# A change to a kernel

A Trainium2 kernel in Tile. Each change is traced through the code before it is run; then its result is given, and at the end why.

## The inputs

From the reference program:

~~~python
D_MODEL = 1024
BATCH = 1
SEQ = 512
DEPTH = 1
DEC_BATCH = 8
DEC_SEQ = 4
PAST_LEN = 4096
PAGE_SIZE = 128
HEAD_A = 64
D_A = D_MODEL
N_HEADS_A = D_A // HEAD_A
D_DECAY_LORA = max(32, round(1.8 * D_MODEL ** 0.5 / 32) * 32)
D_AAA_LORA = max(32, round(1.8 * D_MODEL ** 0.5 / 32) * 32)
D_GATE_LORA = max(32, round(0.6 * D_MODEL ** 0.8 / 32) * 32)
GN_EPS = 64e-5
D_B = D_MODEL
CHUNK = 128
N_GROUPS_B = 8
GROUP_B = D_B // N_GROUPS_B
D_FF = 4 * D_MODEL
D_PLE = 256
N_IN = 3 * D_A + 2 * D_B + 2 * D_MODEL
EPS = 1e-6
kernel_name = "rwkv7_chunk_gmlp_hybrid_step"
_drawn_inputs = setup_inputs
def setup_inputs(seed: int = 0) -> dict:
    key = jax.random.key(seed)
    ks = iter(jax.random.split(key, 40))
    nrm = lambda shape, s: s * jax.random.normal(next(ks), shape, jnp.float32)
    uni = lambda shape, lo, hi: jax.random.uniform(next(ks), shape, jnp.float32, lo, hi)
    L, D = DEPTH, D_MODEL
    return {
        "x_prompt": nrm((BATCH, SEQ, D), 1.0),
        "x_sample": nrm((DEC_BATCH, DEC_SEQ, D), 1.0),
        "state_wkv": nrm((L, DEC_BATCH, N_HEADS_A, HEAD_A, HEAD_A), 0.5),
        "state_shift": nrm((L, DEC_BATCH, D), 1.0),
        "p_prompt": nrm((L, BATCH, SEQ, D_PLE), 1.0),
        "p_sample": nrm((L, DEC_BATCH, DEC_SEQ, D_PLE), 1.0),
        "mix_pre_g": 1.0 + nrm((L, D), 0.05),
        "mix_post_g": 1.0 + nrm((L, D), 0.05),
        "ffn_pre_g": 1.0 + nrm((L, D), 0.05),
        "ffn_post_g": 1.0 + nrm((L, D), 0.05),
        "w_in": nrm((L, D, N_IN), D ** -0.5),
        "mu_rkv": uni((L, 3 * D_A), 0.0, 1.0),
        "mu_wag": uni((L, 3, D), 0.0, 1.0),
        "w0": uni((L, D_A), -3.0, 1.0),
        "w1": nrm((L, D, D_DECAY_LORA), D ** -0.5),
        "w2": nrm((L, D_DECAY_LORA, D_A), 0.1 * D_DECAY_LORA ** -0.5),
        "a0": nrm((L, D_A), 0.5),
        "a1": nrm((L, D, D_AAA_LORA), D ** -0.5),
        "a2": nrm((L, D_AAA_LORA, D_A), 0.3 * D_AAA_LORA ** -0.5),
        "g1": nrm((L, D, D_GATE_LORA), D ** -0.5),
        "g2": nrm((L, D_GATE_LORA, D_A), D_GATE_LORA ** -0.5),
        "k_k": 0.85 + nrm((L, D_A), 0.05),
        "k_a": 1.0 + nrm((L, D_A), 0.05),
        "r_k": nrm((L, N_HEADS_A, HEAD_A), 0.1),
        "lnx_g": 1.0 + nrm((L, D_A), 0.05),
        "lnx_b": nrm((L, D_A), 0.02),
        "vn_g": 1.0 + nrm((L, D_B), 0.05),
        "vn_b": nrm((L, D_B), 0.02),
        "w_s": nrm((L, N_GROUPS_B, CHUNK, CHUNK), 0.5 * CHUNK ** -0.5),
        "b_s": 1.0 + nrm((L, N_GROUPS_B, CHUNK), 0.1),
        "w_out": nrm((L, D, D), D ** -0.5),
        "w_up": nrm((L, D, D_FF), D ** -0.5),
        "w_down": nrm((L, D_FF, D), D_FF ** -0.5),
        "w_pe": nrm((L, D_PLE, D), D_PLE ** -0.5),
        "w_pg": nrm((L, D, D), D ** -0.5),
    }
def setup_inputs(seed=0):
    import zlib
    import numpy as np
    out = dict(_drawn_inputs(seed))
    spreads = {}
    factors = {'w1': 5.821, 'w2': 5.867, 'k_k': 3.183, 'lnx_b': 6.438, 'vn_b': 3.118}
    for name, (base, spread) in spreads.items():
        noise = np.random.default_rng([zlib.crc32(name.encode()), seed]).standard_normal(out[name].shape)
        drawn = base * np.exp(spread * noise) if base else spread * noise
        out[name] = __import__('jax').numpy.asarray(drawn.astype(out[name].dtype))
    for name, factor in factors.items():
        out[name] = (out[name] * factor).astype(out[name].dtype)
    return out
~~~

## The kernel

This version passes the check below. Parts that the changes do not touch are left out, as marked.

~~~python
import ml_dtypes
import numpy as np
import concourse.bass as bass
import concourse.bacc as bacc
import concourse.tile as tile
from concourse import mybir
from concourse.bass_utils import run_bass_kernel_spmd
F32 = mybir.dt.float32
I32 = mybir.dt.int32
F32R = mybir.dt.float32r
BF16 = mybir.dt.bfloat16
AF = mybir.ActivationFunctionType
ALU = mybir.AluOpType
PSUM = bass.MemoryType.PSUM
DRAM = bass.MemoryType.DRAM
D = 1024
KT = D // 128
NP = 512
NB, NS = 8, 4
TS = NB * NS
NT = TS + NP
NX = NB + NT
DFF = 4096
GATES = {2: (0,), 3: (1,), 4: (2,), 5: (3,), 6: (4,), 7: (5,), 8: (6, 7)}
KAPPA = float(0.5 * np.exp(-0.5))
_VEC = ["mu_r", "mu_k", "mu_v", "mu_w", "mu_a", "mu_g", "w0", "a0", "k_k", "k_a", "r_k",
        "lnx_g", "lnx_b", "vn_g", "vn_b", "mix_pre_g", "mix_post_g", "ffn_pre_g", "ffn_post_g"]
_CST = ["ident", "mask0", "mask1", "masks", "maskb", "ones"]
SA, SB = (0, 288), (288, 544)
XA, XB = (8, 296), (296, 552)
# ... lines 31 to 58 left out
def _tiles(w):
    k, n = w.shape
    return np.ascontiguousarray(w.reshape(k // 128, 128, n // 128, 128).transpose(2, 1, 0, 3))
# ... lines 62 to 75 left out
    a["win"] = _tiles(f["w_in"][0])
    w1, a1, g1 = f["w1"][0], f["a1"][0], f["g1"][0]
# ... lines 78 to 88 left out
    ws = f["w_s"][0]
# ... lines 90 to 93 left out
    bs = f["b_s"][0]
# ... lines 95 to 108 left out
_OUT = {"y": (KT, 128, NT), "wkvp": (8, 128, 64), "shift": (128, KT, 9), "wkvs": (8, 128, NB, 64), "cv": (TS, D)}
def _unlayout(r):
    y = r["y"].reshape(D, NT)
    ys = np.ascontiguousarray(y[:, :TS].reshape(D, NS, NB).transpose(2, 1, 0))
    yp = np.ascontiguousarray(y[:, TS:].T)[None]
    wp = np.ascontiguousarray(r["wkvp"].reshape(16, 64, 64).transpose(0, 2, 1))[None, None]
    sh = r["shift"].transpose(2, 1, 0).reshape(9, D)
    ws = np.ascontiguousarray(r["wkvs"].reshape(16, 64, NB, 64).transpose(2, 0, 3, 1))[None]
    cv = np.ascontiguousarray(r["cv"].reshape(NS, NB, D).transpose(1, 0, 2))[None]
    return (yp, ys, wp, np.ascontiguousarray(sh[8:9])[None], ws, np.ascontiguousarray(sh[:8])[None], cv)
def _program(tc, a, o):
    nc = tc.nc
    act, dve, pe, sp, gp = nc.scalar, nc.vector, nc.tensor, nc.sync, nc.gpsimd
    from contextlib import ExitStack
    top = ExitStack()
    cpool = top.enter_context(tc.tile_pool(name="cst", bufs=1))
    hlp = top.enter_context(tc.tile_pool(name="hl", bufs=2 * KT))
    wp = top.enter_context(tc.tile_pool(name="wts", bufs=2))
    ps = top.enter_context(tc.tile_pool(name="ps", bufs=1, space=PSUM))
    def pd(tag):
        return ps.tile([128, 512], F32, name="ps_" + tag, tag=tag, bufs={"d": 2, "s": 2}.get(tag, 1))
    cst = cpool.tile([128, len(_CST), 128], F32, name="cst")
    C = {n: cst[:, j, :] for j, n in enumerate(_CST)}
    vec = cpool.tile([128, len(_VEC), KT], F32, name="vec")
    act.dma_start(out=vec, in_=a["vec"])
    V = {n: vec[:, j, :] for j, n in enumerate(_VEC)}
    der = cpool.tile([128, 10, KT], F32, name="der")
    for j, (n, src, m, c) in enumerate([
            ("om_r", "mu_r", -1.0, 1.0), ("om_k", "mu_k", -1.0, 1.0), ("om_v", "mu_v", -1.0, 1.0),
            ("om_w", "mu_w", -1.0, 1.0), ("om_a", "mu_a", -1.0, 1.0), ("om_g", "mu_g", -1.0, 1.0),
            ("hka", "k_a", 0.5, 0.0), ("omhka", "k_a", -0.5, 1.0), ("w0h", "w0", 0.5, 0.0), ("a0h", "a0", 0.5, 0.0)]):
        V[n] = der[:, j, :]
        dve.tensor_scalar(out=V[n], in0=V[src], scalar1=m, scalar2=c, op0=ALU.mult, op1=ALU.add)
    scanm = cpool.tile([128, 520], BF16, name="scanm")
    act.dma_start(out=scanm, in_=a["scanm"])
    selt = cpool.tile([4, 128], F32R, name="selt")
    blk = cpool.tile([128, 128], F32R, name="blk")
    selw = cpool.tile([128, 2], F32R, name="selw")
# ... lines 147 to 149 left out
    eps = cpool.tile([128, 4], F32, name="eps")
    dve.memset(eps[:, 0:1], 1e-6)
    dve.memset(eps[:, 1:2], 64e-5)
    dve.memset(eps[:, 2:3], 0.0)
    def vcol(n, k):
        return V[n][:, k:k + 1]
    def wsplit(raw, tag, bufs):
        hi = wp.tile(list(raw.shape), F32R, name="w_hi", tag=tag + "hi", bufs=bufs)
        lo = wp.tile(list(raw.shape), F32R, name="w_lo", tag=tag + "lo", bufs=bufs)
        act.copy(out=hi, in_=raw)
        dve.tensor_tensor(out=lo, in0=raw, in1=hi, op=ALU.subtract)
        return hi, lo
    def wload(src, tag="w", kt=KT, bufs=4, scaled=(), k0=0):
        out = ([], [])
        for j in range(0, kt, 4):
            n = min(4, kt - j)
            raw = wp.tile([128, n, 128], F32, name="w_raw", tag=tag + "raw", bufs=2)
            sp.dma_start(out=raw, in_=src[:, j:j + n])
            for c0, c1, v in scaled:
                dve.tensor_tensor(out=raw[:, :, c0:c1], in0=raw[:, :, c0:c1],
                                  in1=V[v][:, k0 + j:k0 + j + n].unsqueeze(2).broadcast_to([128, n, c1 - c0]), op=ALU.mult)
            for q, t in enumerate(wsplit(raw, tag, bufs)):
                out[q].extend(t[:, i] for i in range(n))
        return out
    def dense(out, w, x, cols, ks=range(KT), k0=0, start=True, stop=True):
        ks = list(ks)
        for n, k in enumerate(ks):
            for j, (wi, xi) in enumerate(((0, 0), (0, 1), (1, 0))):
                pe.matmul(out, lhsT=w[wi][k - k0], rhs=x[xi][k][:, cols[0]:cols[1]],
                          start=start and n == 0 and j == 0, stop=stop and n == len(ks) - 1 and j == 2)
    def several(srcs, x, cols, done):
        tags = iter(("d", "d", "b", "s", "s", "m") if len(srcs) > 1 else ("d", "d"))
        p = [[pd(next(tags)) for _ in cols] for _ in srcs]
        for k0 in range(0, KT, 4):
            for src, halves in zip(srcs, p):
                w = wload(src[:, k0:k0 + 4], kt=4)
                for h, c in zip(halves, cols):
                    dense(h[:, 0:c[1] - c[0]], w, x, c, ks=range(k0, k0 + 4), k0=k0, start=k0 == 0, stop=k0 == 4)
        for j, halves in enumerate(p):
            done(j, halves)
    WIN = [(0, 32), (32, 160), (160, 288), (288, 416), (416, 544)]
    def spread(pool, st, tag):
        out = pool.tile([128, NT], F32, name="spread", tag=tag)
        for c0, c1 in (SA, SB):
            p = pd("s")
            for w, (w0, w1) in enumerate(WIN):
                if c0 <= w0 < c1:
                    n = w1 - w0
                    pe.matmul(p[:, w0 - c0:w1 - c0], lhsT=st[0:n, w:w + 1].broadcast_to([n, 128]), rhs=C["ident"][0:n, 0:n],
                              start=True, stop=True)
            act.copy(out=out[:, c0:c1], in_=p[:, 0:c1 - c0])
        return out
    def rsqrt(pool, x, shape, c1, op0, c2, op1, tag):
        y, s, t = (pool.tile(list(shape), F32, name=n, tag=tag + n) for n in ("rq_y", "rq_s", "rq_t"))
        dve.tensor_scalar(out=s, in0=x, scalar1=c1, scalar2=c2, op0=op0, op1=op1)
        dve.tensor_scalar(out=t.bitcast(I32), in0=s.bitcast(I32), scalar1=1, scalar2=None, op0=ALU.logical_shift_right)
        dve.tensor_scalar(out=y.bitcast(I32), in0=t.bitcast(I32), scalar1=-1.0, scalar2=float(0x5F3759DF), op0=ALU.mult,
                          op1=ALU.add)
        for _ in range(3):
            dve.tensor_tensor(out=t, in0=y, in1=y, op=ALU.mult)
            dve.scalar_tensor_tensor(out=t, in0=t, scalar=-0.5, in1=s, op0=ALU.mult, op1=ALU.mult)
            dve.scalar_tensor_tensor(out=y, in0=t, scalar=1.5, in1=y, op0=ALU.add, op1=ALU.mult)
        return y
    def chan_rstd(pool, sumsq, tag):
        p = pd("s")
        dve.memset(p[:, 0:5], 1.0)
        for w, (w0, w1) in enumerate(WIN):
            pe.matmul(p[0:w1 - w0, w:w + 1], lhsT=sumsq[:, w0:w1], rhs=C["ones"][:, 0:1], start=True, stop=True)
        r, s, t = (pool.tile([128, 5], F32, name=n, tag=tag + n) for n in ("cr_r", "cr_s", "cr_t"))
        act.activation(out=r, in_=p[:, 0:5], func=AF.Sqrt, scale=1.0 / D, bias=eps[:, 0:1])
        dve.tensor_scalar(out=s, in0=p[:, 0:5], scalar1=1.0 / D, scalar2=1e-6, op0=ALU.mult, op1=ALU.add)
        dve.reciprocal(out=r, in_=r)
        dve.tensor_tensor(out=t, in0=r, in1=r, op=ALU.mult)
        dve.scalar_tensor_tensor(out=t, in0=t, scalar=-0.5, in1=s, op0=ALU.mult, op1=ALU.mult)
        dve.scalar_tensor_tensor(out=r, in0=t, scalar=1.5, in1=r, op0=ALU.add, op1=ALU.mult)
        return spread(pool, r, tag + "b")
    xh = [hlp.tile([128, NX], F32R, name="xh", tag="hl") for _ in range(KT)]
    xl = [hlp.tile([128, NX], F32R, name="xl", tag="hl") for _ in range(KT)]
    X = (xh, xl)
    with tc.tile_pool(name="p0", bufs=1) as p0:
        xt = p0.tile([128, KT, NX], F32, name="xt")
        acc = p0.tile([128, NT], F32, name="acc0")
        for k in range(KT):
            sp.dma_start(out=xt[:, k], in_=a["xt"][:, k])
            if k == KT - 1:
                sp.dma_start(out=cst, in_=a["cst"])
            sq = acc if k == 0 else p0.tile([128, NT], F32, name="sq0", tag="sq0", bufs=3)
            act.activation(out=sq, in_=xt[:, k, 8:], func=AF.Square)
            if k:
                dve.tensor_tensor(out=acc, in0=acc, in1=sq, op=ALU.add)
        rb = chan_rstd(p0, acc, "r0")
        so = p0.tile([128, KT, 9], F32, name="so")
        for k in range(KT):
            act.copy(out=xh[k][:, 0:8], in_=xt[:, k, 0:8])
            dve.tensor_tensor(out=xl[k][:, 0:8], in0=xt[:, k, 0:8], in1=xh[k][:, 0:8], op=ALU.subtract)
            dve.scalar_tensor_tensor(out=xt[:, k, 8:], in0=xt[:, k, 8:], scalar=vcol("mix_pre_g", k), in1=rb,
                                     op0=ALU.mult, op1=ALU.mult)
            act.copy(out=xh[k][:, 8:], in_=xt[:, k, 8:])
            dve.tensor_tensor(out=xl[k][:, 8:], in0=xt[:, k, 8:], in1=xh[k][:, 8:], op=ALU.subtract)
        act.copy(out=so[:, :, 0:8], in_=xt[:, :, 32:40])
        act.copy(out=so[:, :, 8:9], in_=xt[:, :, NX - 1:NX])
        sp.dma_start(out=o["shift"], in_=so)
    def split_x():
        return [hlp.tile([128, NT], F32R, name="hh", tag="hl") for _ in range(2)]
    rest = ExitStack()
    lor = rest.enter_context(tc.tile_pool(name="lor", bufs=1))
    WH = lor.tile([128, NT], F32R, name="WH")
    AH = lor.tile([128, NT], F32R, name="AH")
    GH = [lor.tile([128, NT], F32R, name=f"GH{j}") for j in range(2)]
    GT = lor.tile([96, NT], F32R, name="GT")
    ew = rest.enter_context(tc.tile_pool(name="ew", bufs=1, reuse_waits="tile"))
    cha = rest.enter_context(tc.tile_pool(name="cha", bufs=1, reuse_waits="tile"))
    with tc.tile_pool(name="dr", bufs=1, space=DRAM) as dr:
        cmd = [dr.tile([128, NT], F32, name=f"cmd{j}") for j in range(KT)]
        ud = [dr.tile([128, NT], F32, name=f"ud{j}") for j in range(KT)]
        mxd = [dr.tile([128, NT], F32, name=f"mxd{j}") for j in range(KT)]
        HS = (slice(0, 64), slice(64, 128))
        c3 = lambda t: t[:, 32:544].rearrange("p (c t) -> p c t", t=64)
        c8 = lambda t: t.rearrange("p (c t) -> p c t", c=8)
        solved = [dr.tile([32, 32, 32], F32, name=f"solved{j}", bufs=1) for j in range(2)]
        def pair_tile(p, name, shape, n):
            pool, b = (cha, 1) if p % n == 0 else (chb, n - 1)
            return pool.tile(shape, F32, name=name, tag=name, bufs=b)
        def rkv(kind, p, pad=0):
            w = wload(a["win"][8 * "rkv".index(kind) + p])
            t = ew.tile([128, NT + pad], F32, name=kind, tag=kind, bufs=2 if kind == "k" else 1)
            pa, pb = pd("d"), pd("d")
            dense(pa[:, 0:296], w, X, (0, 296))
            dense(pb[:, 0:258], w, X, (294, 552))
            mu, om = vcol("mu_" + kind, p), vcol("om_" + kind, p)
            if pad:
                dve.memset(t[:, 0:pad], 0.0)
            u = t[:, pad:]
            act.activation(out=u[:, 0:288], in_=pa[:, 8:296], func=AF.Identity, scale=om)
            act.activation(out=u[:, 288:544], in_=pb[:, 2:258], func=AF.Identity, scale=om)
            for (c0, c1), src in (((0, 32), pa[:, 0:32]), ((33, 288), pa[:, 40:295]), ((288, 544), pb[:, 1:257])):
                dve.scalar_tensor_tensor(out=u[:, c0:c1], in0=src, scalar=mu, in1=u[:, c0:c1], op0=ALU.mult, op1=ALU.add)
            return t
        def head_sum(x, sel, m, ring, tag):
            out = []
            for c0, c1 in (SA, SB):
                n = c1 - c0
                hi = ew.tile([128, 288], F32R, name="hs_hi", tag=tag + "hs_hi", bufs=1)
                lo = ew.tile([128, 288], F32R, name="hs_lo", tag=tag + "hs_lo", bufs=1)
                act.copy(out=hi[:, 0:n], in_=x[:, c0:c1])
                dve.tensor_tensor(out=lo[:, 0:n], in0=x[:, c0:c1], in1=hi[:, 0:n], op=ALU.subtract)
                p_ = pd(ring)[0:m, 0:n]
                pe.matmul(p_, lhsT=sel, rhs=hi[:, 0:n], start=True, stop=False)
                pe.matmul(p_, lhsT=sel, rhs=lo[:, 0:n], start=False, stop=True)
                out.append(p_)
            return out
        def head_inverse(pool, sq, norm, tag, ring):
            rows = ew.tile([2, NT], F32, name="rows", tag="rows", bufs=1)
            for (c0, c1), p_ in zip((SA, SB), head_sum(sq, selw, 2, ring, tag)):
                act.copy(out=rows[:, c0:c1], in_=p_)
            st = pool.tile([64, 17], F32, name="st", tag=tag + "st", bufs=1)
            for h in range(2):
                gp.dma_start(out=st[32 * h:32 * h + 32], in_=rows[h:h + 1].rearrange("o (a b) -> o a b", b=17))
            y = rsqrt(pool, st, (64, 17), *norm, tag)
            q = pool.tile([64, 2, 17], F32R, name="q", tag=tag + "q", bufs=1)
            dve.tensor_copy(out=q[:, 0], in_=y)
            dve.tensor_tensor(out=q[:, 1], in0=y, in1=q[:, 0], op=ALU.subtract)
            inv = pool.tile([4, NT], F32R, name="inv", tag=tag + "inv", bufs=1)
            for j in range(2):
                for h in range(2):
                    gp.dma_start(out=inv[2 * j + h:2 * j + h + 1].rearrange("o (a b) -> o a b", b=17),
                                 in_=q[32 * h:32 * h + 32, j])
            return inv
        def head_spread(inv, ring):
            out = []
            for c0, c1 in (SA, SB):
                p_ = pd(ring)
                pe.matmul(p_[:, 0:c1 - c0], lhsT=selt, rhs=inv[:, c0:c1], start=True, stop=True)
                out.append(p_[:, 0:c1 - c0])
            return out
        def lora2(pool, p, s0):
            l2 = f"l2{s0}"
            raw = pool.tile([128, 2, 128], F32, name="l2raw", tag=l2 + "raw", bufs=1)
            sp.dma_start(out=raw, in_=a["lora2"][p, :, s0:s0 + 2])
            hi = pool.tile([128, 2, 128], F32R, name="l2hi", tag=l2 + "hi", bufs=1)
            lo = pool.tile([128, 2, 128], F32R, name="l2lo", tag=l2 + "lo", bufs=1)
            act.copy(out=hi, in_=raw)
            dve.tensor_tensor(out=lo, in0=raw, in1=hi, op=ALU.subtract)
            if s0 == 2:
                dve.tensor_tensor(out=hi[64:96, 1], in0=raw[64:96, 1], in1=hi[64:96, 1], op=ALU.subtract)
            return hi, lo
        S = [{} for _ in range(8)]
        def front(p):
# ... lines 338 to 340 left out
            sq = ew.tile([128, NT], F32, name="sq", tag="tmp", bufs=1)
# ... lines 342 to 345 left out
            ta = ew.tile([128, NT], F32, name="ta", tag="ta", bufs=1)
            F = ew.tile([128, 8, 65], F32, name="F", tag="F", bufs=1)
            Fp = pair_tile(p, "Fp", [128, 8, 1], 3)
            Ts = ew.tile([128, 40], F32, name="Ts", tag="Ts", bufs=2)
# ... lines 350 to 374 left out
            E = ew.tile([128, 8, 65], F32, name="E", tag="E", bufs=1)
            Es = ew.tile([128, 40], F32, name="Es", tag="Es", bufs=2)
            Fs = ew.tile([128, 40], F32, name="Fs", tag="Fs", bufs=2)
# ... lines 378 to 384 left out
            kk = ew.tile([128, NT], F32, name="kk", tag="kk", bufs=1)
# ... lines 386 to 389 left out
            KR = pair_tile(p, "KR", [128, 8, 2, 64], 3)
            KRs = ew.tile([128, 2, 32], F32, name="KRs", tag="KRs", bufs=2)
            BK = ew.tile([128, 8, 2, 64], F32, name="BK", tag="BK", bufs=1)
            BKs = ew.tile([128, 2, 32], F32, name="BKs", tag="BKs", bufs=2)
# ... lines 394 to 403 left out
            ks = ew.tile([128, NT], F32, name="ks", tag="tmp", bufs=1)
# ... lines 405 to 416 left out
            M = pair_tile(p, "M", [128, 8, 2, 128], 2)
# ... lines 418 to 427 left out
            Ms = ew.tile([64, 2, 64], F32, name="Ms", tag="Ms", bufs=2)
# ... lines 429 to 434 left out
            scr = dr.tile([32, 32, 32], F32, name="scr", tag="scr", bufs=2)
# ... lines 436 to 444 left out
            BKT = pair_tile(p, "BKT", [128, 8, 128], 2)
# ... lines 446 to 451 left out
            BKTs = ew.tile([64, 128], F32, name="BKTs", tag="BKTs", bufs=2)
# ... lines 453 to 458 left out
            ZV = pair_tile(p, "ZV", [128, 9, 128], 2)
            SV = ew.tile([64, 128], F32, name="SV", tag="SV", bufs=2)
# ... lines 461 to 473 left out
            sv = pair_tile(p, "sv", [128, NT], 3)
# ... lines 475 to 478 left out
        def samples(p):
            s = S[p]
            Y = s["Y"]
            SV, Ms, KRs = s["SV"], s["Ms"], s["KRs"]
            Z0 = ewb.tile([128, NB, 64], F32, name="Z0", tag="Z0", bufs=1)
# ... lines 484 to 494 left out
            XT = ewb.tile([128, 64], F32, name="XT", tag="XT", bufs=1)
# ... lines 496 to 498 left out
            Xm = ewb.tile([32, 128], F32, name="Xm", tag="Xm", bufs=1)
# ... lines 500 to 502 left out
            for it in range(3):
# ... lines 504 to 506 left out
                if it < 2:
                    y = ewb.tile([32, 128], F32, name="ysub", tag="ysub", bufs=2)
# ... lines 509 to 518 left out
            for r in HS:
                SX = ewb.tile([64, NB, 64], F32, name="SX", tag="SX", bufs=1)
# ... lines 521 to 526 left out
        def solve(p):
            s = S[p]
            M, scr, out = s["M"], s["scr"], solved[p % 2]
            Xi = ewb.tile([64, 16, 16], F32, name="Xi", tag="Xi", bufs=1)
# ... lines 531 to 533 left out
            tmp = ewb.tile([64, 64], F32, name="tmpi", tag="tmpi", bufs=1)
# ... lines 535 to 544 left out
            XD = ewb.tile([128, 8, 32], F32, name="XD", tag="XD", bufs=1)
# ... lines 546 to 548 left out
            TT = pair_tile(p, "TT", [128, 8, 64], 2)
            dve.memset(TT, 0.0)
            XN = ewb.tile([128, 8, 32], F32, name="XN", tag="XN", bufs=1)
            M2 = ewb.tile([128, 8, 32], F32, name="M2", tag="M2", bufs=1)
# ... lines 553 to 568 left out
            XN = ewb.tile([128, 8, 32], F32, name="XN2", tag="XN", bufs=1)
            M2 = ewb.tile([128, 8, 32], F32, name="M22", tag="M2", bufs=1)
# ... lines 571 to 595 left out
        def chain(p):
            s = S[p]
            M, ZV, KR, TT, F, Y = s["M"], s["ZV"], s["KR"], s["TT"], s["F"], s["Y"]
            for c in range(8):
# ... lines 600 to 607 left out
                Xc = ewb.tile([128, 64], F32, name="Xc", tag="Xc", bufs=3)
# ... lines 609 to 611 left out
                if c:
                    for h, r in enumerate(HS):
                        pe.matmul(py[r, 0:64], lhsT=zv[h][r], rhs=KR[r, c, 1], start=True, stop=False)
                    ZP = ewb.tile([128, 64], F32, name="ZP", tag="ZP", bufs=3)
# ... lines 616 to 638 left out
                if c == 7:
                    yield 0.1
                    fin = ewb.tile([128, 64], F32, name="fin", tag="fin", bufs=1)
                    dve.tensor_tensor(out=fin, in0=pz[:, 0:64], in1=ZP, op=ALU.add)
                    sp.dma_start(out=o["wkvp"][p], in_=fin)
                for h, r in enumerate(HS):
                    pe.matmul(py[r, 0:64], lhsT=zv[h], rhs=M[:, c, h, 64:128], start=c == 0, stop=True)
                yield 1
                act.copy(out=Y[:, 32 + 64 * c:96 + 64 * c], in_=py[:, 0:64])
        def back(p):
            s = S[p]
            Y = s["Y"]
            for (c0, c1), p_ in zip((SA, SB), head_sum(Y, blk, 128, "b", "y")):
                dve.scalar_tensor_tensor(out=Y[:, c0:c1], in0=p_, scalar=-1.0 / 64, in1=Y[:, c0:c1],
                                         op0=ALU.mult, op1=ALU.add)
            yield 1
            sq = ewb.tile([128, NT], F32, name="sqy", tag="sqy", bufs=1)
            act.activation(out=sq, in_=Y, func=AF.Square)
            inv = head_inverse(ewb, sq, (1.0 / 64, ALU.mult, 64e-5, ALU.add), "y", "b")
            yield 6
            for (c0, c1), iv in zip((SA, SB), head_spread(inv, "b")):
                dve.tensor_tensor(out=Y[:, c0:c1], in0=Y[:, c0:c1], in1=iv, op=ALU.mult)
            act.activation(out=Y, in_=Y, func=AF.Identity, scale=vcol("lnx_g", p), bias=vcol("lnx_b", p))
            dve.tensor_tensor(out=Y, in0=Y, in1=s["sv"], op=ALU.add)
            yield 1.5
            hi, lo = lora2(ewb, p, 2)
            for c0, c1 in (SA, SB):
                n = c1 - c0
                p_ = pd("b")
# ... lines 668 to 673 left out
        def gates(p):
            s = S[p]
            cm = ewb.tile([128, NT], F32, name="cm", tag="cm", bufs=2)
            u = ewb.tile([128, NT], F32, name="ul", tag="ul", bufs=1)
            sp.dma_start(out=cm, in_=cmd[p])
            sp.dma_start(out=u, in_=ud[p])
            for col in (48, 40):
                w = wload(a["win"][col + p])
                t = ewb.tile([128, NT], F32, name="gt", tag="gt", bufs=2)
                for (c0, c1), x in zip((SA, SB), (XA, XB)):
                    p_ = pd("d")
                    dense(p_[:, 0:c1 - c0], w, X, x)
                    act.activation(out=t[:, c0:c1], in_=p_[:, 0:c1 - c0], func=AF.Tanh, scale=0.5)
                    yield 2.8
                if col == 48:
                    dve.tensor_tensor(out=cm, in0=cm, in1=u, op=ALU.mult)
                    dve.scalar_tensor_tensor(out=cm, in0=t, scalar=1.0, in1=cm, op0=ALU.add, op1=ALU.mult)
            while not s.get("done"):
                yield 0.5
            Y = s["Y"]
# ... lines 694 to 696 left out
            if p < 7:
                sp.dma_start(out=mxd[p], in_=cm)
        cost = {}
        def weave(*items):
            live = [[it[2], (it[3] - it[2]) / cost.get(it[0], 40.0), it] for it in items]
            spent = {it[0]: 0.0 for it in items}
            while live:
                x = min((x for x in live if len(x[2]) < 5 or x[2][4]()), key=lambda x: x[0])
                try:
                    c = next(x[2][1])
                    spent[x[2][0]] += c
                    x[0] += c * x[1]
                except StopIteration:
                    live.remove(x)
            cost.update(spent)
        late_stack = ExitStack()
        late = late_stack.enter_context(tc.tile_pool(name="late", bufs=1, reuse_waits="tile"))
        vn = late.tile([128, 5, D], F32, name="vn")
        vg = late.tile([TS, D], F32, name="vg")
        vb = late.tile([TS, D], F32, name="vb")
        bs = late.tile([128, 8, 128], F32, name="bs")
        bs4 = late.tile([128, 8, TS], F32, name="bs4")
        ws = late.tile([128, 8, 128], F32, name="ws")
        ws4 = late.tile([TS, 8, TS], F32, name="ws4")
        def gv_done(j, halves):
            gv = late.tile([128, NT], F32, name="gv", tag="gv", bufs=2)
            for (c0, c1), p in zip((SA, SB), halves):
                act.activation(out=gv[:, c0:c1], in_=p[:, 0:c1 - c0], func=AF.Gelu)
            p = pd("s")
            for q in range(4):
                pe.transpose(out=p[:, q * 128:(q + 1) * 128], in_=gv[:, 32 + 128 * q:160 + 128 * q], identity=C["ident"])
            act.copy(out=vn[:, 1:5, j * 128:(j + 1) * 128], in_=p.rearrange("p (q c) -> p q c", c=128))
            p = pd("s")
            pe.transpose(out=p[0:32, 0:128], in_=gv[:, 0:32], identity=C["ident"])
            act.copy(out=vn[0:32, 0, j * 128:(j + 1) * 128], in_=p[0:32, 0:128])
        several([a["win"][32 + j] for j in range(3)], X, (XA, XB), gv_done)
        sp.dma_start(out=bs, in_=a["bs"].partition_broadcast(128))
        sp.dma_start(out=bs4, in_=a["bs4"].partition_broadcast(128))
        sp.dma_start(out=ws, in_=a["ws"])
        sp.dma_start(out=ws4, in_=a["ws4"])
        sp.dma_start(out=vg, in_=a["vng"].partition_broadcast(TS))
        sp.dma_start(out=vb, in_=a["vnb"].partition_broadcast(TS))
        for j in range(3, KT):
            several([a["win"][32 + j]], X, (XA, XB), lambda _, halves: gv_done(j, halves))
        def chunk_mix():
            st = late.tile([128, 5, 2, 6], F32, name="st")
            ag = late.tile([128, 5, 2], F32, name="ag")
            nm = late.tile([128, 5], F32, name="nm")
            dve.memset(ag, 1.0)
            for hh in range(2):
                for w in range(5):
                    n = 32 if w == 0 else 128
                    dve.bn_stats(out=st[0:n, w, hh], in_=vn[0:n, w, hh * 512:(hh + 1) * 512])
            for w in range(5):
                n = 32 if w == 0 else 128
                dve.bn_aggr(out=ag[0:n, w], in_=st[0:n, w])
            rq = rsqrt(late, ag[:, :, 1], (128, 5), 1.0, ALU.mult, 1e-6, ALU.add, "v")
            dve.scalar_tensor_tensor(out=nm, in0=ag[:, :, 0], scalar=-1.0, in1=rq, op0=ALU.mult, op1=ALU.mult)
            yield 4
            for w in range(5):
                n = 32 if w == 0 else 128
                if w % 2:
                    act.activation(out=vn[0:n, w], in_=vn[0:n, w], func=AF.Identity, scale=rq[0:n, w:w + 1],
                                   bias=nm[0:n, w:w + 1])
                else:
                    dve.tensor_scalar(out=vn[0:n, w], in0=vn[0:n, w], scalar1=ag[0:n, w, 0:1], scalar2=rq[0:n, w:w + 1],
                                      op0=ALU.subtract, op1=ALU.mult)
            dve.tensor_tensor(out=ws[0:64, :, 0:64], in0=ws[0:64, :, 0:64],
                              in1=C["mask1"][0:64, 64:128].unsqueeze(1).broadcast_to([64, 8, 64]), op=ALU.mult)
            dve.tensor_tensor(out=ws[64:128, :, 64:128], in0=ws[64:128, :, 64:128],
                              in1=C["mask0"][64:128, 64:128].unsqueeze(1).broadcast_to([64, 8, 64]), op=ALU.mult)
            dve.memset(ws[64:128, :, 0:64], 0.0)
            dve.tensor_tensor(out=ws4, in0=ws4, in1=C["masks"][0:32, 32:64].unsqueeze(1).broadcast_to([TS, 8, TS]),
                              op=ALU.mult)
            yield 2
            for j in range(0, 8, 4):
                p = pd("m")
                pe.matmul(p, lhsT=C["ones"], rhs=ws[:, j:j + 4].rearrange("p a t -> p (a t)"), start=True, stop=True)
                for i in range(4):
                    dve.scalar_tensor_tensor(out=bs[:, j + i], in0=p[:, 128 * i:128 * i + 128], scalar=vcol("vn_b", j + i),
                                             in1=bs[:, j + i], op0=ALU.mult, op1=ALU.add)
            p = pd("m")
            pe.matmul(p[:, 0:256], lhsT=C["ones"][0:32], rhs=ws4.rearrange("p a t -> p (a t)"), start=True, stop=True)
            for j in range(8):
                dve.scalar_tensor_tensor(out=bs4[:, j], in0=p[:, 32 * j:32 * j + 32], scalar=vcol("vn_b", j),
                                         in1=bs4[:, j], op0=ALU.mult, op1=ALU.add)
            yield 3
            for j in range(KT):
                cm = late.tile([128, NT], F32, name="cm", tag="cm", bufs=2)
                p = pd("cx")
                for q in range(4):
                    pe.matmul(p[:, q * 128:(q + 1) * 128], lhsT=vn[:, 1 + q, j * 128:(j + 1) * 128], rhs=ws[:, j],
                              start=True, stop=True)
                dve.scalar_tensor_tensor(out=cm[:, 32:].rearrange("p (q t) -> p q t", q=4),
                                         in0=p.rearrange("p (q t) -> p q t", q=4), scalar=vcol("vn_g", j),
                                         in1=bs[:, j].unsqueeze(1).broadcast_to([128, 4, 128]), op0=ALU.mult, op1=ALU.add)
                p = pd("cy")
                pe.matmul(p[:, 0:32], lhsT=vn[0:32, 0, j * 128:(j + 1) * 128], rhs=ws4[:, j], start=True, stop=True)
                dve.scalar_tensor_tensor(out=cm[:, 0:32], in0=p[:, 0:32], scalar=vcol("vn_g", j), in1=bs4[:, j],
                                         op0=ALU.mult, op1=ALU.add)
                sp.dma_start(out=cmd[j], in_=cm)
                yield 2
            dve.tensor_tensor(out=vn[0:32, 0], in0=vn[0:32, 0], in1=vg, op=ALU.mult)
            dve.tensor_tensor(out=vn[0:32, 0], in0=vn[0:32, 0], in1=vb, op=ALU.add)
            sp.dma_start(out=o["cv"], in_=vn[0:32, 0])
        def mlp_u(j):
            u = ew.tile([128, NT], F32, name="u", tag="u", bufs=1)
            w = wload(a["win"][24 + j])
            for (c0, c1), x in zip((SA, SB), (XA, XB)):
                p = pd("d")
                dense(p[:, 0:c1 - c0], w, X, x)
                act.activation(out=u[:, c0:c1], in_=p[:, 0:c1 - c0], func=AF.Gelu)
            sp.dma_start(out=ud[j], in_=u)
        CUTS = [[(0, 64, "om_w"), (64, 128, "mu_w")], [(0, 64, "om_a"), (64, 128, "mu_a")], [(0, 128, "om_g")],
                [(0, 128, "mu_g")], [(0, 32, "om_g"), (32, 64, "mu_g")]]
        def lora_mm(t):
            w = wload(a["lora1"][t], scaled=CUTS[t])
            p = [pd("d"), pd("d")]
            dense(p[0][:, 0:296], w, X, (0, 296))
            dense(p[1][:, 0:256], w, X, (296, 552))
            return p
        def shifted(p, r0, n):
            u = late.tile([128, NT], F32, name="u2", tag="u2", bufs=2)
            act.copy(out=u[0:n, 0:32], in_=p[0][r0:r0 + n, 0:32])
            dve.memset(u[0:n, 32:33], 0.0)
            act.copy(out=u[0:n, 33:289], in_=p[0][r0:r0 + n, 40:296])
            act.copy(out=u[0:n, 289:544], in_=p[1][r0:r0 + n, 0:255])
            return u
        def added(p, u, n):
            h = late.tile([128, NT], F32, name="hid", tag="hid", bufs=2)
            dve.tensor_tensor(out=h[0:n, 0:288], in0=p[0][0:n, 8:296], in1=u[0:n, 0:288], op=ALU.add)
            dve.tensor_tensor(out=h[0:n, 288:544], in0=p[1][0:n, 0:256], in1=u[0:n, 288:544], op=ALU.add)
            return h
# ... lines 830 to 836 left out
        act.copy(out=AH[0:64], in_=h[0:64])
# ... lines 838 to 851 left out
        def each(fn, js, c):
            for j in js:
                fn(j)
                yield c
        weave(("front", front(0), 0, 1), ("mix", chunk_mix(), 0, 0.7), ("u", each(mlp_u, range(0, 4), 5.6), 0, 1))
        late_stack.close()
        ewb = rest.enter_context(tc.tile_pool(name="ewb", bufs=1, reuse_waits="tile"))
        chb = rest.enter_context(tc.tile_pool(name="chb", bufs=1, reuse_waits="tile"))
        zero = ewb.tile([32, 8, 32], F32, name="zero", tag="Xi", bufs=1)
# ... lines 861 to 864 left out
        for p in range(-1, 9):
            st = []
            if 0 <= p < 8:
                S[p]["Y"] = ewb.tile([128, NT], F32, name="Y", tag="Y", bufs=3)
# ... lines 869 to 881 left out
        for j in range(KT):
            m = S[j]["mixed"]
            if j < 7:
                m = ewb.tile([128, NT], F32, name="mixed", tag="gt", bufs=2)
# ... lines 886 to 892 left out
    with tc.tile_pool(name="fin", bufs=1, reuse_waits="tile") as fp:
        def columns(srcs, x, done):
            several(srcs[:3], x, (SA, SB), done)
            for j in range(3, len(srcs)):
                several([srcs[j]], x, (SA, SB), lambda _, parts: done(j, parts))
        h = fp.tile([128, KT, NT], F32, name="h")
        sp.dma_start(out=h, in_=a["xt"][:, :, 8:])
        cm = [fp.tile([128, NT], F32, name=f"cm{j}") for j in range(KT)]
        pe_sb = fp.tile([128, KT, NT], F32, name="pe_sb")
        acc = fp.tile([128, NT], F32, name="acc")
        tmp = lambda n: fp.tile([128, NT], F32, name=n, tag="ftmp", bufs=4)
        def add_sq(j, sq):
            if j == 0:
                dve.tensor_copy(out=acc, in_=sq)
            else:
                dve.tensor_tensor(out=acc, in0=acc, in1=sq, op=ALU.add)
        def wout_done(j, parts):
            sq = tmp("sq")
            for q, (c0, c1) in zip(parts, (SA, SB)):
                act.activation(out=cm[j][:, c0:c1], in_=q[:, 0:c1 - c0], func=AF.Identity, scale=vcol("mix_post_g", j))
                act.activation(out=sq[:, c0:c1], in_=q[:, 0:c1 - c0], func=AF.Square)
            add_sq(j, sq)
        columns([a["wout"][j] for j in range(KT)], mx, wout_done)
        r1 = chan_rstd(fp, acc, "r")
        pt = fp.tile([128, 2, NT], F32, name="pt")
        sp.dma_start(out=pt, in_=a["pt"])
        P = ([], [])
        for k in range(2):
            P[0].append(fp.tile([128, NT], F32R, name="ph", tag="pp", bufs=4))
            P[1].append(fp.tile([128, NT], F32R, name="pl", tag="pp", bufs=4))
            act.copy(out=P[0][k], in_=pt[:, k])
            dve.tensor_tensor(out=P[1][k], in0=pt[:, k], in1=P[0][k], op=ALU.subtract)
        def embed(js):
            for j in js:
                w = wload(a["wpe"][j], kt=2)
                for tag, (c0, c1) in zip(("cx", "cy"), (SA, SB)):
                    p_ = pd(tag)
                    dense(p_[:, 0:c1 - c0], w, P, (c0, c1), ks=range(2))
                    act.copy(out=pe_sb[:, j, c0:c1], in_=p_[:, 0:c1 - c0])
# ... lines 932 to 947 left out
        for blk in range(4):
            ax = ([], [])
            def up_done(j, parts):
                t = tmp("t")
                for q, (c0, c1) in zip(parts, (SA, SB)):
                    dve.scalar_tensor_tensor(out=t[:, c0:c1], in0=q[:, 0:c1 - c0], scalar=0.0, in1=r2[:, c0:c1],
                                             op0=ALU.max, op1=ALU.mult)
                hi = fp.tile([128, NT], F32R, name="ah", tag="ax", bufs=20)
                lo = fp.tile([128, NT], F32R, name="al", tag="ax", bufs=20)
                act.activation(out=hi, in_=t, func=AF.Square)
                dve.tensor_tensor(out=t, in0=t, in1=t, op=ALU.mult)
                dve.tensor_tensor(out=lo, in0=t, in1=hi, op=ALU.subtract)
                ax[0].append(hi)
                ax[1].append(lo)
            def down_done(j, parts):
                for q, (c0, c1) in zip(parts, (SA, SB)):
                    if blk == 0:
                        act.copy(out=cm[j][:, c0:c1], in_=q[:, 0:c1 - c0])
                    else:
                        dve.tensor_tensor(out=cm[j][:, c0:c1], in0=cm[j][:, c0:c1], in1=q[:, 0:c1 - c0], op=ALU.add)
                if blk == 3:
                    sq = tmp("sq")
                    act.activation(out=sq, in_=cm[j], func=AF.Square)
                    add_sq(j, sq)
# ... lines 972 to 976 left out
        for j in range(KT):
# ... lines 978 to 984 left out
            hx[1].append(lo)
        def gate_done(j, parts):
            sg = tmp("sg")
            for q, (c0, c1) in zip(parts, (SA, SB)):
                act.activation(out=sg[:, c0:c1], in_=q[:, 0:c1 - c0], func=AF.Sigmoid)
                dve.tensor_tensor(out=sg[:, c0:c1], in0=sg[:, c0:c1], in1=pe_sb[:, j, c0:c1], op=ALU.mult)
                dve.tensor_tensor(out=sg[:, c0:c1], in0=sg[:, c0:c1], in1=h[:, j, c0:c1], op=ALU.add)
                sp.dma_start(out=o["y"][j, :, c0:c1], in_=sg[:, c0:c1])
        columns([a["wpg"][j] for j in range(KT)], hx, gate_done)
    top.close()
def kernel(**inputs):
    arrays = _layout(inputs)
    nc = bacc.Bacc("TRN2", target_bir_lowering=False, num_devices=1)
    a = {n: nc.dram_tensor(f"in_{n}", v.shape, mybir.dt.from_np(v.dtype), kind="ExternalInput").ap() for n, v in arrays.items()}
    o = {n: nc.dram_tensor(f"out_{n}", s, F32, kind="ExternalOutput").ap() for n, s in _OUT.items()}
    with tile.TileContext(nc) as tc:
        _program(tc, a, o)
    r = run_bass_kernel_spmd(nc, [{f"in_{n}": v for n, v in arrays.items()}], core_ids=[0])
    return _unlayout({n: r.results[0][f"out_{n}"] for n in _OUT})
~~~

## The check

Each version is built for the chip and then run in the instruction-level simulator with its race detector on. The run must end, and the outputs must be finite and agree with the reference within bounds. A version can fail by a data race, a semaphore race, a deadlock, NaN or inf, wrong values, a read of memory that it has not written, or a refusal by the build. The simulator fills memory that was never written with NaN and refuses most reads of bytes that still belong to an earlier tile. Tile gives a tile its slot at its first write; tiles of one tag take their slots in the order in which the code first writes them, while other ready work may be reordered; a deadlock over slots is found when the kernel is built.

## Change 1, to the kernel above

~~~diff
--- before.py
+++ after.py
@@ -210,11 +210,15 @@
             dve.scalar_tensor_tensor(out=t, in0=t, scalar=-0.5, in1=s, op0=ALU.mult, op1=ALU.mult)
             dve.scalar_tensor_tensor(out=y, in0=t, scalar=1.5, in1=y, op0=ALU.add, op1=ALU.mult)
         return y
-    def chan_rstd(pool, sumsq, tag):
+    def chan_sums(parts):
         p = pd("s")
         dve.memset(p[:, 0:5], 1.0)
         for w, (w0, w1) in enumerate(WIN):
-            pe.matmul(p[0:w1 - w0, w:w + 1], lhsT=sumsq[:, w0:w1], rhs=C["ones"][:, 0:1], start=True, stop=True)
+            for j, sq in enumerate(parts):
+                pe.matmul(p[0:w1 - w0, w:w + 1], lhsT=sq[:, w0:w1], rhs=C["ones"][:, 0:1], start=j == 0,
+                          stop=j == len(parts) - 1)
+        return p
+    def chan_inv(pool, p, tag):
         r, s, t = (pool.tile([128, 5], F32, name=n, tag=tag + n) for n in ("cr_r", "cr_s", "cr_t"))
         act.activation(out=r, in_=p[:, 0:5], func=AF.Sqrt, scale=1.0 / D, bias=eps[:, 0:1])
         dve.tensor_scalar(out=s, in0=p[:, 0:5], scalar1=1.0 / D, scalar2=1e-6, op0=ALU.mult, op1=ALU.add)
@@ -222,33 +226,12 @@
         dve.tensor_tensor(out=t, in0=r, in1=r, op=ALU.mult)
         dve.scalar_tensor_tensor(out=t, in0=t, scalar=-0.5, in1=s, op0=ALU.mult, op1=ALU.mult)
         dve.scalar_tensor_tensor(out=r, in0=t, scalar=1.5, in1=r, op0=ALU.add, op1=ALU.mult)
-        return spread(pool, r, tag + "b")
+        return r
+    def chan_rstd(pool, sumsq, tag):
+        return spread(pool, chan_inv(pool, chan_sums([sumsq]), tag), tag + "b")
     xh = [hlp.tile([128, NX], F32R, name="xh", tag="hl") for _ in range(KT)]
     xl = [hlp.tile([128, NX], F32R, name="xl", tag="hl") for _ in range(KT)]
     X = (xh, xl)
-    with tc.tile_pool(name="p0", bufs=1) as p0:
-        xt = p0.tile([128, KT, NX], F32, name="xt")
-        acc = p0.tile([128, NT], F32, name="acc0")
-        for k in range(KT):
-            sp.dma_start(out=xt[:, k], in_=a["xt"][:, k])
-            if k == KT - 1:
-                sp.dma_start(out=cst, in_=a["cst"])
-            sq = acc if k == 0 else p0.tile([128, NT], F32, name="sq0", tag="sq0", bufs=3)
-            act.activation(out=sq, in_=xt[:, k, 8:], func=AF.Square)
-            if k:
-                dve.tensor_tensor(out=acc, in0=acc, in1=sq, op=ALU.add)
-        rb = chan_rstd(p0, acc, "r0")
-        so = p0.tile([128, KT, 9], F32, name="so")
-        for k in range(KT):
-            act.copy(out=xh[k][:, 0:8], in_=xt[:, k, 0:8])
-            dve.tensor_tensor(out=xl[k][:, 0:8], in0=xt[:, k, 0:8], in1=xh[k][:, 0:8], op=ALU.subtract)
-            dve.scalar_tensor_tensor(out=xt[:, k, 8:], in0=xt[:, k, 8:], scalar=vcol("mix_pre_g", k), in1=rb,
-                                     op0=ALU.mult, op1=ALU.mult)
-            act.copy(out=xh[k][:, 8:], in_=xt[:, k, 8:])
-            dve.tensor_tensor(out=xl[k][:, 8:], in0=xt[:, k, 8:], in1=xh[k][:, 8:], op=ALU.subtract)
-        act.copy(out=so[:, :, 0:8], in_=xt[:, :, 32:40])
-        act.copy(out=so[:, :, 8:9], in_=xt[:, :, NX - 1:NX])
-        sp.dma_start(out=o["shift"], in_=so)
     def split_x():
         return [hlp.tile([128, NT], F32R, name="hh", tag="hl") for _ in range(2)]
     rest = ExitStack()
@@ -710,18 +693,35 @@
                     live.remove(x)
             cost.update(spent)
         late_stack = ExitStack()
-        late = late_stack.enter_context(tc.tile_pool(name="late", bufs=1, reuse_waits="tile"))
-        vn = late.tile([128, 5, D], F32, name="vn")
-        vg = late.tile([TS, D], F32, name="vg")
-        vb = late.tile([TS, D], F32, name="vb")
-        bs = late.tile([128, 8, 128], F32, name="bs")
-        bs4 = late.tile([128, 8, TS], F32, name="bs4")
-        ws = late.tile([128, 8, 128], F32, name="ws")
-        ws4 = late.tile([TS, 8, TS], F32, name="ws4")
+        early = late_stack.enter_context(tc.tile_pool(name="early", bufs=1, reuse_waits="tile"))
+        vn = early.tile([128, 5, D], F32, name="vn")
+        lent = [t for n, b in (("k", 2), ("u", 1), ("ta", 1), ("kk", 1), ("r", 1))
+                for t in (ew.tile([128, NT], F32R, name="gx", tag=n, bufs=b) for _ in range(b))]
+        lent += [ew.tile([128, 8, 2, 64], F32R, name="gx", tag="BK", bufs=1).rearrange("p a b c -> p (a b c)"),
+                 ew.tile([128, NT + 32], F32R, name="gx", tag="v", bufs=1),
+                 cha.tile([128, NT], F32R, name="gx", tag="sv", bufs=1),
+                 cha.tile([128, 8, 2, 64], F32R, name="gx", tag="KR", bufs=1).rearrange("p a b c -> p (a b c)"),
+                 cha.tile([128, 8, 128], F32R, name="gx", tag="BKT", bufs=1).rearrange("p a b -> p (a b)")]
+        t = cha.tile([128, 9, 128], F32R, name="gx", tag="ZV", bufs=1).rearrange("p a b -> p (a b)")
+        lent += [t[:, 0:NT], t[:, NT:2 * NT]]
+        t = cha.tile([128, 8, 2, 128], F32R, name="gx", tag="M", bufs=1).rearrange("p a b c -> p (a b c)")
+        lent += [t[:, j * NT:(j + 1) * NT] for j in range(3)]
+        G = ([t[:, 0:NT] for t in lent[0:KT]], [t[:, 0:NT] for t in lent[KT:2 * KT]])
+        p0_stack = ExitStack()
+        p0 = p0_stack.enter_context(tc.tile_pool(name="p0", bufs=1, reuse_waits="tile"))
+        xt = p0.tile([128, KT, NX], F32, name="xt")
+        sqs = []
+        rb = None
+        def x_in(k):
+            sp.dma_start(out=xt[:, k], in_=a["xt"][:, k])
+            act.activation(out=G[0][k], in_=xt[:, k, 8:], func=AF.Identity, scale=vcol("mix_pre_g", k))
+            dve.scalar_tensor_tensor(out=G[1][k], in0=xt[:, k, 8:], scalar=vcol("mix_pre_g", k), in1=G[0][k], op0=ALU.mult,
+                                     op1=ALU.subtract)
         def gv_done(j, halves):
-            gv = late.tile([128, NT], F32, name="gv", tag="gv", bufs=2)
+            gv = early.tile([128, NT], F32, name="gv", tag="gv", bufs=2)
             for (c0, c1), p in zip((SA, SB), halves):
-                act.activation(out=gv[:, c0:c1], in_=p[:, 0:c1 - c0], func=AF.Gelu)
+                dve.tensor_tensor(out=gv[:, c0:c1], in0=p[:, 0:c1 - c0], in1=rb[:, c0:c1], op=ALU.mult)
+                act.activation(out=gv[:, c0:c1], in_=gv[:, c0:c1], func=AF.Gelu)
             p = pd("s")
             for q in range(4):
                 pe.transpose(out=p[:, q * 128:(q + 1) * 128], in_=gv[:, 32 + 128 * q:160 + 128 * q], identity=C["ident"])
@@ -729,15 +729,64 @@
             p = pd("s")
             pe.transpose(out=p[0:32, 0:128], in_=gv[:, 0:32], identity=C["ident"])
             act.copy(out=vn[0:32, 0, j * 128:(j + 1) * 128], in_=p[0:32, 0:128])
-        several([a["win"][32 + j] for j in range(3)], X, (XA, XB), gv_done)
+        trio = [[pd(t) for t in tags] for tags in (("d", "d"), ("b", "cx"), ("cy", "m"))]
+        acc = None
+        for k0 in (0, 4):
+            for j, halves in enumerate(trio):
+                w = wload(a["win"][32 + j][:, k0:k0 + 4], kt=4)
+                if j == 0:
+                    for k in range(k0, k0 + 4):
+                        x_in(k)
+                    if k0 == 4:
+                        sp.dma_start(out=cst, in_=a["cst"])
+                for h, c in zip(halves, (SA, SB)):
+                    dense(h[:, 0:c[1] - c[0]], w, G, c, ks=range(k0, k0 + 4), k0=k0, start=k0 == 0, stop=k0 == 4)
+                if k0 == 0 or j == 0:
+                    for k in ((0, 1), (2, 3), (4, 5))[j] if k0 == 0 else (6, 7):
+                        sq = p0.tile([128, NT], F32, name="sq0", tag="sq0", bufs=3)
+                        act.activation(out=sq, in_=xt[:, k, 8:], func=AF.Square)
+                        if acc is None:
+                            acc = sq
+                        else:
+                            t = p0.tile([128, NT], F32, name="acc0", tag="acc0", bufs=2)
+                            dve.tensor_tensor(out=t, in0=acc, in1=sq, op=ALU.add)
+                            acc = t
+                elif j == 1:
+                    sums = chan_sums([acc])
+                    r0 = chan_inv(p0, sums, "r0")
+                else:
+                    rb = spread(p0, r0, "r0b")
+        for j, halves in enumerate(trio):
+            gv_done(j, halves)
+        so = p0.tile([128, KT, 9], F32, name="so")
+        def x_norm(k):
+            act.copy(out=xh[k][:, 0:8], in_=xt[:, k, 0:8])
+            dve.tensor_tensor(out=xl[k][:, 0:8], in0=xt[:, k, 0:8], in1=xh[k][:, 0:8], op=ALU.subtract)
+            dve.scalar_tensor_tensor(out=xt[:, k, 8:], in0=xt[:, k, 8:], scalar=vcol("mix_pre_g", k), in1=rb,
+                                     op0=ALU.mult, op1=ALU.mult)
+            act.copy(out=xh[k][:, 8:], in_=xt[:, k, 8:])
+            dve.tensor_tensor(out=xl[k][:, 8:], in0=xt[:, k, 8:], in1=xh[k][:, 8:], op=ALU.subtract)
+        for j in range(3, KT):
+            several([a["win"][32 + j]], G, (SA, SB), lambda _, halves: gv_done(j, halves))
+            for k in {3: (0, 1), 4: (2, 3), 5: (4, 5), 6: (6, 7)}.get(j, ()):
+                x_norm(k)
+        act.copy(out=so[:, :, 0:8], in_=xt[:, :, 32:40])
+        act.copy(out=so[:, :, 8:9], in_=xt[:, :, NX - 1:NX])
+        sp.dma_start(out=o["shift"], in_=so)
+        p0_stack.close()
+        late = late_stack.enter_context(tc.tile_pool(name="late", bufs=1, reuse_waits="tile"))
+        vg = late.tile([TS, D], F32, name="vg")
+        vb = late.tile([TS, D], F32, name="vb")
+        bs = late.tile([128, 8, 128], F32, name="bs")
+        bs4 = late.tile([128, 8, TS], F32, name="bs4")
+        ws = late.tile([128, 8, 128], F32, name="ws")
+        ws4 = late.tile([TS, 8, TS], F32, name="ws4")
         sp.dma_start(out=bs, in_=a["bs"].partition_broadcast(128))
         sp.dma_start(out=bs4, in_=a["bs4"].partition_broadcast(128))
         sp.dma_start(out=ws, in_=a["ws"])
         sp.dma_start(out=ws4, in_=a["ws4"])
         sp.dma_start(out=vg, in_=a["vng"].partition_broadcast(TS))
         sp.dma_start(out=vb, in_=a["vnb"].partition_broadcast(TS))
-        for j in range(3, KT):
-            several([a["win"][32 + j]], X, (XA, XB), lambda _, halves: gv_done(j, halves))
         def chunk_mix():
             st = late.tile([128, 5, 2, 6], F32, name="st")
             ag = late.tile([128, 5, 2], F32, name="ag")
~~~

### Trace

1. Hunks in the diff's order.
 - `chan_rstd` is split into `chan_sums(parts)` (one PSUM tile of tag `s`), `chan_inv` (tags `cr_r`, `cr_s`, `cr_t`) and the old `spread`.
 - The first block, pool `p0`, which loaded `xt` and `cst`, summed squares, normalised, and wrote `xh`, `xl` and `shift`, is removed from its early place.
 - Pool `early` takes `vn` and `gv`. Sixteen F32R views `G` are borrowed from `ew` and `cha` tags `k,u,ta,kk,r,BK,v,sv,KR,BKT,ZV,M`.
 - A new `p0` holds `xt`, `sq0` (3), `acc0` (2), `so`; `x_in(k)` loads a slice and writes its G pair.
 - `gv_done` multiplies by `rb`.
 - `trio` holds six PSUM tiles (d, d, b, cx, cy, m) over two k halves; squares, sums, `rb` and the `cst` load are interleaved.
 - `x_norm` runs in the loop for j 3 to 6. `p0` closes, and `late` opens with `vg, vb, bs, bs4, ws, ws4`.

2. `chan_sums` with one part: `start=j == 0`, `stop=j == len(parts) - 1` are both True for j=0. Each window writes a fresh column of the bank, after the memset to 1.0. By the Trainium skill's PSUM page, `first_mm` clears bits and not data, and nothing accumulates across columns here. The five values equal the old ones; closed.

3. Is the count of `lent` right? k gives 2, then u, ta, kk, r make 6; BK, v, sv, KR, BKT make 11; ZV adds 2 for 13; M adds 3 for 16, which is 2*KT. Widths: BK and KR 1024, BKT 1024, v 576, ZV 1152 against 2*544=1088, M 2048 against 3*544=1632. Every slice `[:, 0:NT]` fits.

4. Can the borrowed tags deadlock? Each tile is first written in `x_in`, before any tile of `front` or `mlp_u` with the same tag. The last readers of G are the `several` calls up to j=7, all ahead of the weave in code. No G tile needs a slot that a later tile holds; closed by that order. Part of `front` is left out, but its printed tile calls use these tags only after this point.

5. PSUM budget: d 2, s 2, b, cx, cy, m is 8 banks. The six trio tiles take d, d, b, cx, cy, m, and only `s` remains, for `chan_sums`, `spread` and the transposes. `chan_inv` reads the sums tile before `spread` asks for its two `s` slots, so a slot comes free. Each half has its own bank, so `start=k0 == 0` and `stop=k0 == 4` leave the partial sum alive between halves.

6. Space: p0 holds xt 17664, sq0 6528, acc0 4352, r0b 2176, so 288 and a few small tiles, about 31100 bytes. The `late` pool that replaces it holds vg, vb, bs, ws at 4096 each, bs4 and ws4 at 1024 each, and cm, u2, hid at 4352 each, 31488 bytes, besides small tiles. Both sit above `early` (20480 + 4352), whose contents were in the old `late`. The peak is not raised.

7. Operands: `G[0][k]` is rounded by ScalarE from `xt` times `mix_pre_g`, and `G[1][k]` is the remainder from VectorE; both are SBUF. The new product in `gv_done` has one PSUM input and one SBUF input, within the VectorE limit of one PSUM tensor. Its `rb` is set by the last trio trip before any `gv_done` call.

8. Who writes `xt` before each read? Run the trio loop.
 - k0=0, j=0: `for k in range(k0, k0 + 4): x_in(k)` loads xt slices 0, 1, 2, 3. Squares use `((0, 1), (2, 3), (4, 5))[j]`, so 0 and 1: written.
 - k0=0, j=1: squares of 2 and 3: written.
 - k0=0, j=2: the guard `if k0 == 0 or j == 0` holds, and the tuple gives (4, 5). The line is `act.activation(out=sq, in_=xt[:, k, 8:], func=AF.Square)` with k=4 and then 5.
 - k0=4, j=0: only here does `x_in(k)` run for 4, 5, 6, 7.

9. Does another line load `xt[:, 4]` earlier? The old block that loaded all eight slices is removed, and `sp.dma_start(out=xt[:, k], in_=a["xt"][:, k])` now stands only inside `x_in`, called only under `if j == 0`. At k0=0 that covers 0 to 3. The conditional expression binds as `(tuple[j]) if k0 == 0 else (6, 7)`, so no other reading of it moves 4 and 5.

10. Could scheduling repair it? The tile's dependencies follow the code's order: the read of slice 4 precedes its DMA, so that pair is ordered as a read followed by a later write. The DMA is made to wait for the square, not the reverse. The square therefore reads 544 elements per partition of `xt` that nothing wrote. No earlier SBUF pool is closed before this place, so those bytes hold the simulator's NaN fill.

11. Consequence: `sq` for k=4 enters `acc`, then `chan_sums`, `r0`, `rb`, and through `gv_done` and `x_norm` all later values. Any NaN in outputs follows from the unwritten read and comes after it.

12. Remaining places. `cst` is loaded at k0=4, j=0, ahead of the first use of `ones` (k0=4, j=1) and of `ident` in `spread`. `sq0` keeps three slots; k=0's tile is read with k=1's sum and freed. `x_norm` covers all k from 0 to 7 before `so` reads slices 32:40 and NX-1. The `j` in the lambda is read within the same trip.

13. Weighing: borrowed slots, banks and space hold. The read of `xt[:, 4, 8:]` and `xt[:, 5, 8:]` before their load is certain on every schedule and comes first. The forecast is a failure by reading memory that was never written, with NaN as its downstream sign.

Verdict before the run: it reads memory that it has not written, or goes out of bounds (chance of passing: 3 in 100).

### Result

The version read memory that it had not written, or went out of bounds.

~~~text
RuntimeError: Attempt to read data for sbuf tensor xt_171 (id: 49) accessed memory that's uninitialized
~~~

## Trying a fix

Step 8 found it: `xt_171` in the message is the tile `xt`, whose slices 4 and 5 are squared at `k0 == 0`, `j == 2`, before `x_in`. The repair moves both squares behind those loads; `k0 == 4`, `j == 0` still precedes `chan_sums`.

~~~diff
--- before.py
+++ after.py
@@ -743,5 +743,5 @@
                     dense(h[:, 0:c[1] - c[0]], w, G, c, ks=range(k0, k0 + 4), k0=k0, start=k0 == 0, stop=k0 == 4)
                 if k0 == 0 or j == 0:
-                    for k in ((0, 1), (2, 3), (4, 5))[j] if k0 == 0 else (6, 7):
+                    for k in ((0, 1), (2, 3), ())[j] if k0 == 0 else (4, 5, 6, 7):
                         sq = p0.tile([128, NT], F32, name="sq0", tag="sq0", bufs=3)
                         act.activation(out=sq, in_=xt[:, k, 8:], func=AF.Square)
~~~

Slices 0 to 3 are squared in the first k half and slices 4 to 7 after all four second-half loads, so each enters `acc` once, in the old order. The tags `sq0` with three slots and `acc0` with two keep the same write sequence, and no space is added. The remaining risk is a second fault in the borrowed `G` tiles, the trio's PSUM tiles or a left-out line, which the early stop could have hidden; the printed order supports a pass. Chance of passing: 87 in 100.

The patched version passed the check.

The run confirms that moving the squares of slices 4 and 5 clears the refused read and that the outputs then agree in the simulator; the patched version was not run on a chip. The patch cures the fault, and the only dependency that it adds is that of each of the two squares on the load that it needs. It gives up placing those two squares in the first k half. Calling `x_in` for 4 and 5 ahead of `k0 == 0`, `j == 2`, and not again later, was another place to mend.

## Why change 1 failed

The deciding rule is from the code: a slice must be written before the line that reads it, because dependencies follow code order. Before the change, the removed block loaded each slice just before its own square, within the same trip.

A chip would be harmed too, by the code: two of eight squares would be taken of stale bytes, so `rb` would be wrong, with no error raised (not run).

The trace in hindsight. Step 8 decided it by running the trio loop with its real trip numbers, and step 9 closed the escape by showing no other load of slices 4 and 5. Step 10 gave the order of read and DMA.

Step 4 rests on partly left-out `front`. The refused read bears out steps 8 to 10; the patched version's pass settles slots and space in the builder, not on a chip.

To carry over. When a change interleaves loads with their readers in a loop, tabulate for each trip which slices have been loaded and which are read, including the trip before the second batch of loads.
